# A change to a kernel

A Trainium2 kernel in raw Bass. Each change is traced through the code before it is run; then its result is given, and at the end why.

## The inputs

From the reference program:

~~~python
D_MODEL = 2048
BATCH = 1
SEQ = 256
DEPTH = 1
GRID_W = 64
NA_HEADS = 8
NA_HEAD_DIM = 128
NA_WIDTH = NA_HEADS * NA_HEAD_DIM
NA_MAX_ROWS = 8
NA_COLS = 16
S5_GROUP = 16
S5_GROUPS = 64
S5_WIDTH = S5_GROUP * S5_GROUPS
S5_STATE = 64
D_FF = 256 * (-(-8 * D_MODEL // (3 * 256)))
IN_COLS = 3 * NA_WIDTH + S5_WIDTH + 2 * D_MODEL
LN_EPS = 1e-5
DEEPNORM_ALPHA = (2.0 * DEPTH) ** 0.25
DEEPNORM_BETA = (8.0 * DEPTH) ** -0.25
kernel_name = "hybrid_natten_s5_gated_deepnorm"
_drawn_inputs = setup_inputs
def setup_inputs(seed: int = 0) -> dict:
    key = jax.random.key(seed)
    ks = jax.random.split(key, 32)
    f32 = jnp.float32
    L = DEPTH
    nrm = lambda k, shape, sc: jax.random.normal(k, shape, f32) * sc
    n = jnp.arange(S5_STATE, dtype=f32)
    return {
        "x": nrm(ks[0], (BATCH, SEQ, D_MODEL), 1.0),
        "w_in": nrm(ks[1], (L, D_MODEL, IN_COLS), D_MODEL ** -0.5),
        "b_gate": nrm(ks[2], (L, 2 * D_MODEL), 0.02),
        "na_rpb": nrm(ks[3], (L, NA_HEADS, 2 * NA_MAX_ROWS - 1, 2 * NA_COLS - 1), 0.1),
        "w_na_out": nrm(ks[4], (L, NA_WIDTH, D_MODEL), NA_WIDTH ** -0.5),
        "s5_a_re": -0.5 + nrm(ks[5], (L, 2, S5_GROUPS, S5_STATE), 0.01),
        "s5_a_im": math.pi * n + nrm(ks[6], (L, 2, S5_GROUPS, S5_STATE), 0.01),
        "s5_log_dt": jax.random.uniform(ks[7], (L, 2, S5_GROUPS), f32, math.log(1e-3), math.log(1e-1)),
        "s5_b_re": nrm(ks[8], (L, 2, S5_GROUPS, S5_STATE, S5_GROUP), (2 * S5_GROUP) ** -0.5),
        "s5_b_im": nrm(ks[9], (L, 2, S5_GROUPS, S5_STATE, S5_GROUP), (2 * S5_GROUP) ** -0.5),
        "s5_c_re": nrm(ks[10], (L, 2, S5_GROUPS, S5_GROUP, S5_STATE), (2 * S5_STATE) ** -0.5),
        "s5_c_im": nrm(ks[11], (L, 2, S5_GROUPS, S5_GROUP, S5_STATE), (2 * S5_STATE) ** -0.5),
        "s5_d": nrm(ks[12], (L, S5_GROUPS, S5_GROUP), 1.0),
        "w_glu": nrm(ks[13], (L, S5_WIDTH, S5_WIDTH), S5_WIDTH ** -0.5),
        "b_glu": nrm(ks[14], (L, S5_WIDTH), 0.02),
        "w_s5_out": nrm(ks[15], (L, S5_WIDTH, D_MODEL), S5_WIDTH ** -0.5),
        "w_out": nrm(ks[16], (L, D_MODEL, D_MODEL), DEEPNORM_BETA * D_MODEL ** -0.5),
        "ln1_g": 1.0 + nrm(ks[17], (L, D_MODEL), 0.02),
        "ln1_b": nrm(ks[18], (L, D_MODEL), 0.02),
        "w_ffn_gate": nrm(ks[19], (L, D_MODEL, D_FF), D_MODEL ** -0.5),
        "w_ffn_up": nrm(ks[20], (L, D_MODEL, D_FF), D_MODEL ** -0.5),
        "w_ffn_down": nrm(ks[21], (L, D_FF, D_MODEL), DEEPNORM_BETA * D_FF ** -0.5),
        "ln2_g": 1.0 + nrm(ks[22], (L, D_MODEL), 0.02),
        "ln2_b": nrm(ks[23], (L, D_MODEL), 0.02),
    }
def setup_inputs(seed=0):
    import zlib
    import numpy as np
    out = dict(_drawn_inputs(seed))
    spreads = {}
    factors = {'b_gate': 52.792,
     'na_rpb': 8.0,
     's5_a_re': 64.0,
     's5_a_im': 60.592,
     's5_log_dt': 62.0,
     's5_b_re': 64.0,
     's5_b_im': 64.0,
     's5_c_re': 64.0,
     's5_c_im': 64.0,
     'b_glu': 56.612,
     'ln1_g': 2.712,
     'ln1_b': 2.726,
     'ln2_g': 8.015,
     'ln2_b': 8.153}
    for name, (base, spread) in spreads.items():
        noise = np.random.default_rng([zlib.crc32(name.encode()), seed]).standard_normal(out[name].shape)
        drawn = base * np.exp(spread * noise) if base else spread * noise
        out[name] = __import__('jax').numpy.asarray(drawn.astype(out[name].dtype))
    for name, factor in factors.items():
        out[name] = (out[name] * factor).astype(out[name].dtype)
    return out
~~~

## The kernel

This version passes the check below. Parts that the changes do not touch are left out, as marked.

~~~python
from contextlib import ExitStack
import numpy as np
import concourse.bass as bass
from concourse import mybir
F32 = mybir.dt.float32
F32R = mybir.dt.float32r
I32 = mybir.dt.int32
ALU = mybir.AluOpType
ACT = mybir.ActivationFunctionType
AX = mybir.AxisListType
P = 128
T = 256
TT = T // P
D = 2048
KD = D // P
HEADS = 8
DH = 128
GRID_W = 64
ROWS = T // GRID_W
# ... lines 20 to 22 left out
SW = 1024
KS = SW // P
GROUPS = 64
# ... lines 26 to 40 left out
TILES = 8
Q = 4
NB = T // Q
AT, BT = 4, 8
BASE = 2 * AT + 2 * BT
O_AC, O_AS, O_BC, O_BS = 0, AT, 2 * AT, 2 * AT + BT
TOK = np.arange(T).reshape(NB, Q).T.reshape(-1)
# ... lines 48 to 54 left out
H_WO = H_S5O + KD
H_FF = H_WO + 4 * (KD // 2)
# ... lines 57 to 79 left out
def build(nc, wstream, xT, xtok, bc_rows, params, bias, cols, lnrows, out):
    ctx = ExitStack()
    with ctx:
# ... lines 83 to 85 left out
        def sem(name):
            return ctx.enter_context(nc.semaphore(name))
# ... lines 88 to 94 left out
        lnm = at("lnm", [P, TT, 8], F32, 73.375)
# ... lines 96 to 102 left out
        scratch = at("scratch", [P, 32, GROUPS], F32, 74)
        sq = at("sq", [P, 2, GROUPS], F32, 82)
# ... lines 105 to 109 left out
        ef = at("ef", [P, 4, TILES, NB], F32, 168)
# ... lines 111 to 113 left out
        kp = at("kp", [P, 2, Q, GROUPS], F32, 186)
        lp = at("lp", [P, 2, Q, GROUPS], F32, 188)
        r4 = at("r4", [P, GROUPS], F32, 190)
        base = at("base", [P, GROUPS, BASE], F32, 190.25)
        pt = at("pt", [P, 4, 256], F32, 196.25)
        pb = at("pb", [P, 512], F32, 128)
# ... lines 120 to 122 left out
        bcn = at("bcn", [P, 2, 2, 2, TILES, 16], F32, 202.25)
# ... lines 124 to 126 left out
        S = at("S", [P, TT, T], F32, 216.25)
# ... lines 128 to 131 left out
        hp = at("hp", [P, TT, D], F32, 162)
# ... lines 133 to 136 left out
        mrow = at("mrow", [P, TT, P], F32, 206.25)
# ... lines 138 to 140 left out
        ps = [ctx.enter_context(nc.psum_tensor(f"bank{i}", [P, 512], F32)) for i in range(8)]
        VB, YB, AB, WB = 3, 5, 6, 7
        u_dram = nc.dram_tensor("u_dram", [P, KS, T], F32, kind="Internal").ap()
# ... lines 144 to 147 left out
        uv_copied, loop_copied, res_added = sem("uv_copied"), sem("loop_copied"), sem("res_added")
# ... lines 149 to 151 left out
        col_landed, par_landed = sem("col_landed"), sem("par_landed")
        const_step = sem("const_step")
        par_step, angles_ready, par_done, tab_step = sem("par_step"), sem("angles_ready"), sem("par_done"), sem("tab_step")
        zeroed = sem("zeroed")
# ... lines 156 to 161 stand in the diff
        w_round, w_evac = sem("w_round"), sem("w_evac")
        v_staged = [sem("v_staged0"), sem("v_staged1")]
        bias_staged = [sem("bias_staged0"), sem("bias_staged1")]
        v_ready, v_read = sem("v_ready"), sem("v_read")
        tab_prod, tab_ready, e_mirror, e_ready, r_ready = (sem(n) for n in ("tab_prod", "tab_ready", "e_mirror", "e_ready", "r_ready"))
        w_formed, z_scanned, p_formed, s_ready = (sem(n) for n in ("w_formed", "z_scanned", "p_formed", "s_ready"))
# ... lines 168 to 173 left out
        glu_sig, glu_y, glu_hi, glu_lo = (sem(n) for n in ("glu_sig", "glu_y", "glu_hi", "glu_lo"))
        so_gated, mix_ready, mix_hi, mix_lo = sem("so_gated"), sem("mix_ready"), sem("mix_hi"), sem("mix_lo")
# ... lines 176 to 182 stand in the diff
        in_cross, x_cross, x_summed = sem("in_cross"), sem("x_cross"), sem("x_summed")
        g_cross, g_summed, u_cross, u_summed = (sem(n) for n in ("g_cross", "g_summed", "u_cross", "u_summed"))
        ln2_norm, ln2_gain, ln2_mul = sem("ln2_norm"), sem("ln2_gain"), sem("ln2_mul")
        ln2_turned, mrow_ready, ln2_row, ones_ready, warm_ready = (
            sem(n) for n in ("ln2_turned", "mrow_ready", "ln2_row", "ones_ready", "warm_ready"))
# ... lines 188 to 222 left out
        def _(sp):
# ... lines 224 to 232 left out
            def stage_bc(f):
                sp.dma_start(bcn[:, f % 2, :, :, :, :].rearrange("p b r t n -> p (b r t n)"), bc_rows[:, f, :]
                             ).then_inc(bc_staged[f % 2], 16)
# ... lines 236 to 304 left out
            sp.dma_start(lnrow[:, 1, 1536:D], lnrows[3:4, 1536:D].to_broadcast([P, 512])).then_inc(ln2_landed, 16)
# ... lines 306 to 311 left out
            for i in LN2_STORES:
# ... lines 313 to 317 left out
                sp.dma_start(out[t * P:(t + 1) * P, b], hp[:, t, b]).then_inc(stored, 16)
            sp.wait_ge(stored, 16 * len(LN2_STORES))
        @block.gpsimd
        def _(pool):
# ... lines 322 to 329 left out
            pool.memset(lnm[:, :, 7:8], 1.0).then_inc(ones_ready, 1)
# ... lines 331 to 353 left out
            ac, as_ = base[:, :, O_AC:O_AC + AT], base[:, :, O_AS:O_AS + AT]
            bc, bs = base[:, :, O_BC:O_BC + BT], base[:, :, O_BS:O_BS + BT]
            step(pool.memset(bc[:, :, 0:1], 1.0))
            step(pool.memset(bs[:, :, 0:1], 0.0))
            pool.wait_ge(angles_ready, 1)
            square(*(scratch[:, i, :].rearrange("p (g o) -> p g o", o=1) for i in (13, 14)))
# ... lines 360 to 366 left out
                cmul(bc[:, :, n:2 * n], bs[:, :, n:2 * n], bc[:, :, 0:n], bs[:, :, 0:n], n)
            def a_rows():
# ... lines 369 to 414 stand in the diff
                v, b = hp[:, n // 4, n % 4 * 512:n % 4 * 512 + 512], slice(n % 4 * 512, n % 4 * 512 + 512)
                pool.wait_ge(mid_ready, 2 * n + 2)
# ... lines 417 to 421 left out
            for n, i in enumerate(LN2_POOL):
                v, b = hp[:, i // 4, i % 4 * 512:i % 4 * 512 + 512], slice(i % 4 * 512, i % 4 * 512 + 512)
# ... lines 424 to 428 left out
        def _(act):
            def split_hi(m, c):
# ... lines 431 to 433 left out
                act.activation(whi[:, c % SPL, :], raw[:, c % RAW, :], ACT.Copy).then_inc(hi_ready, 1)
            def store_v(b):
                act.wait_ge(uv_copied, KS + 2 * b + 2)
                act.dma_start(v_dram[:, 512 * b:512 * b + 512].rearrange("(t p) n -> p t n", p=P), vout[:, :, :]
                              ).then_inc(v_stored[b], 16)
            def spread_b(f):
                act.wait_ge(b_formed, 2 * f + 2)
# ... lines 441 to 444 left out
                for g in range(2):
                    h = slice(64 * g, 64 * g + 64)
                    act.activation(bp[h, :, :, :, 16 * g:16 * g + 16].rearrange("p r t j n -> p (r t j) n"),
                                   pt[h, :, :].rearrange("p a (m n) -> p (a m) n", n=16), ACT.Copy).then_inc(b_spread, 1)
            def spread_c(f):
                act.wait_ge(c_formed, 2 * f + 2)
                if f == 0:
                    act.wait_ge(zeroed, 3)
                if f >= 2:
                    act.wait_ge(y_done, 2 * f - 2)
                for g in range(2):
                    h = slice(64 * g, 64 * g + 64)
                    act.activation(cp[h, f % 2, :, :, 1:Q + 1, 16 * g:16 * g + 16].rearrange("p r t j n -> p (r t) j n"),
                                   mt[h, :, :, :].rearrange("p i a (t j n) -> p (i a t) j n", j=Q, n=16), ACT.Copy
                                   ).then_inc(c_spread, 1)
            def form_c0(f):
                act.wait_ge(bc_staged[f % 2], 16 * (f // 2) + 16)
# ... lines 462 to 465 left out
                for g in range(2):
                    h = slice(64 * g, 64 * g + 64)
                    act.activation(cp[h, f % 2, :, :, 0, 16 * g:16 * g + 16].rearrange("p r t n -> p (r t) n"),
                                   bcn[h, f % 2, 1, :, :, :].rearrange("p r t n -> p (r t) n"), ACT.Copy).then_inc(c0_ready, 1)
            def decay_row(f):
# ... lines 471 to 475 left out
                act.activation(rr[:, :, 1:NB], r4[:, TILES * f:TILES * f + TILES].rearrange("p (t o) -> p t o", o=1)
                               .to_broadcast([P, TILES, NB - 1]), ACT.Copy).then_inc(r_ready, 1)
            def mirror(f):
                h = NB // 2
                act.wait_ge(tab_ready, 2 * f + 2)
                act.activation(ef[:, 0, :, 0:h], ef[:, 0, :, NB - 1:h - 1:-1], ACT.Copy).then_inc(e_mirror, 1)
                act.activation(ef[:, 2, :, 0:h], ef[:, 2, :, NB - 1:h - 1:-1], ACT.Copy, scale=-1.0).then_inc(e_mirror, 1)
                act.wait_ge(e_mirror, 2 * f + 2)
                act.activation(ef[:, 1::2, :, :].rearrange("p e t n -> p e (t n)"),
                               ef[:, 2:3, :, :].rearrange("p e t n -> p e (t n)").to_broadcast([P, 2, TILES * NB]), ACT.Copy,
                               scale=-1.0).then_inc(e_ready, 1)
            def keep_wb(f, g):
# ... lines 488 to 490 left out
                act.activation(wb[:, g % 2, 4 * (g // 2):4 * (g // 2) + 4, :].rearrange("p t n -> p (t n)"), ps[WB][:, :],
                               ACT.Copy).then_inc(w_evac, 1)
            def keep_lags(f):
# ... lines 494 to 496 left out
                act.activation(lags[:, :, :].rearrange("p m n -> p (m n)"), ps[WB][:, 0:224], ACT.Copy).then_inc(w_evac, 1)
# ... lines 498 to 501 left out
            def cross_in(t, c):
                act.wait_ge(w_used, c + 1)
                act.activation(u[:, t, :], ps[bank_of(N_U + t)][:, T:2 * T], ACT.Copy).then_inc(in_cross, 1)
            act.dma_start(scratch[:, 0:3, :], params).then_inc(par_landed, 16)
            for i in range(XP):
                act.wait_ge(x_landed[i], 16)
                act.activation(act16[:, 2 * i:2 * i + 2, 0, :], xraw[:, 2 * i:2 * i + 2, :], ACT.Copy).then_inc(x_hi, 1)
                if i < 2:
                    act.wait_ge(raw_landed[0] if i else half_landed, 16)
                    act.activation(whi[:, 0, 512 * i:512 * i + 512], raw[:, 0, 512 * i:512 * i + 512], ACT.Copy
                                   ).then_inc(hi_ready if i else half_hi, 1)
                elif i in X_TO_W and X_TO_W[i] < 3:
                    split_hi(0, X_TO_W[i])
            for c in range(3, H_LOOP):
# ... lines 516 to 520 left out
                    act.wait_ge(uv_copied, t + 1)
                    act.dma_start(u_dram[:, t, :], u[:, t, :]).then_inc(u_stored, 16)
                if c == 14:
# ... lines 524 to 533 stand in the diff
                    mirror(0)
                if c == 31:
                    keep_lags(0)
# ... lines 537 to 544 left out
            def softmax_norm(f):
                act.wait_ge(sum_inv, f + 1)
                for t in range(TT):
                    act.activation(S[:, t, :], S[:, t, :], ACT.Copy, scale=sm[:, 3, t:t + 1]).then_inc(p_ready, 1)
# ... lines 549 to 553 left out
            def pt_copy(f):
# ... lines 555 to 557 left out
                act.activation(PT[:, :, :].rearrange("p t n -> p (t n)"), ps[AB][:, :], ACT.Copy).then_inc(pt_ready, 1)
            def attn_hi(f):
                act.wait_ge(pv_done, f + 1)
                act.activation(act8a[:, f, 0, :], ps[AB][:, 0:T], ACT.Copy).then_inc(att_hi, 1)
            def loop_copy(f, o):
# ... lines 563 to 565 left out
                act.activation(loop_home(f, o), ps[bank_of(N_LOOP + o)][:, T:2 * T], ACT.Copy).then_inc(loop_cross, 1)
            for f in range(HEADS):
                for j in range(PER_F):
# ... lines 569 to 578 left out
                    if f == 0:
                        if j == 1:
                            act.wait_ge(w_used, H_V + 16)
                            act.wait_ge(v_stored[0], 16)
                            for t in range(TT):
                                act.activation(vout[:, t, :], ps[bank_of(N_V + 2 + t)][:, :], ACT.Copy).then_inc(uv_copied, 1)
# ... lines 585 to 656 left out
            def glu_split(t):
                act.wait_ge(glu_y, t + 1)
                act.activation(act8b[:, t, 0, :], u[:, t, :], ACT.Copy).then_inc(glu_hi, 1)
            def mix_split(t):
                act.wait_ge(mix_ready, t + 1)
                act.activation(act16[:, t, 0, :], ga[:, t, :], ACT.Copy).then_inc(mix_hi, 1)
            for j in range(8):
                split_hi(0, H_GLU + j)
                t = 8 + j
                act.activation(ga[:, t, :], ga[:, t, :], ACT.Sigmoid, bias=col[:, t:t + 1]).then_inc(ga_sig, 1)
# ... lines 667 to 672 left out
            for j in range(8):
# ... lines 674 to 685 left out
                for t in (2 * j, 2 * j + 1):
                    act.activation(gs[:, t, :], gs[:, t, :], ACT.Sigmoid, bias=col[:, 16 + t:17 + t]).then_inc(gs_sig, 1)
# ... lines 688 to 698 left out
            def load_sqrt(e):
                if e > 0:
                    act.wait_ge(sqrt_loaded, e)
                act.activation(lnm[:, 0, 5:6], eps1[:, :], ACT.Sqrt).then_inc(sqrt_loaded, 1)
            def mid_split_hi(n, b):
                act.wait_ge(mid_ready, n + 1)
                act.activation(mid[:, bass.ds(n, 1), 0, :], ev2[:, b:b + 1, :], ACT.Copy).then_inc(mid_hi, 1)
            def cross_gate(m, i, b, c):
                act.wait_ge(w_used, 12 * m + (H_FF + c + 1))
                act.activation(gsum[:, b, :], ps[bank_of(N_FF + 2 * i)][:, T:2 * T], ACT.Copy).then_inc(g_cross, 1)
            def cross_up(n, i, b, used):
# ... lines 710 to 712 left out
                act.activation(usum[:, b, :], ps[bank_of(N_FF + (2 * i + 1) % 6)][:, T:2 * T], ACT.Copy).then_inc(u_cross, 1)
# ... lines 714 to 718 left out
            for c in range(3):
                split_hi(0, H_FF + c)
            act.wait_ge(const_step, 2)
# ... lines 722 to 727 stand in the diff
                if g >= 2:
                    act.wait_ge(hT_lo, g - 1)
                act.activation(hT[:, g % 2, 0, :], ps[4 + g % 2][:, 0:T], ACT.Identity, scale=col[:, 40 + t:41 + t],
                               bias=col[:, 56 + t:57 + t]).then_inc(hT_f32, 1)
# ... lines 732 to 737 stand in the diff
                split_hi(0, H_FF + c)
                if c == 6:
                    cross_gate(0, 0, 0, 4)
                if c == 7:
                    gate(0, 0, 0)
                    cross_up(0, 0, 0, H_FF + 6)
# ... lines 744 to 746 left out
                if c == 9:
                    gate(1, 1, 1)
                    cross_up(1, 1, 1, H_FF + 8)
# ... lines 750 to 781 left out
            load_sqrt(1)
            act.wait_ge(ln_step, 2)
# ... lines 784 to 794 stand in the diff
                dve.wait_ge(hi_ready, 12 * m + (c + 1))
                dve.tensor_tensor(wlo[:, c % SPL, :], raw[:, c % RAW, :], whi[:, c % SPL, :].bitcast(F32), ALU.subtract
                                  ).then_inc(lo_ready, 1)
            def low(o, full, hi, s):
                dve.tensor_tensor(o, full, hi.bitcast(F32), ALU.subtract).then_inc(s, 1)
# ... lines 800 to 804 left out
            (ARE, AIM, DT, X, Y, NI, RR, EM, EX, H1, H2, SH, CH, CY, SY, KR, KI, T0, T1, T2, P0, P1) = (
                scratch[:, i, :] for i in range(22))
# ... lines 807 to 812 left out
            def reduce_exp(v):
                ts(T0, v, -87.0, 88.5, ALU.max, ALU.min)
                ts(NI, T0, 1.4426950408889634, MAGIC, ALU.mult, ALU.add)
                ts(NI, NI, MAGIC, None, ALU.subtract)
                stt(RR, NI, -LN2_HI, T0, ALU.mult, ALU.add)
                stt(RR, NI, -LN2_LO, RR, ALU.mult, ALU.add)
            def exp_poly(part):
                if part == 0:
                    ts(P0, RR, EXP_C[-1], None, ALU.mult)
                for c in EXP_C[-2:1:-1] if part == 0 else EXP_C[1::-1]:
                    stt(P0, P0, c, RR, ALU.add, ALU.mult)
                if part == 1:
                    stt(P0, P0, 1.0, RR, ALU.add, ALU.mult)
# ... lines 826 to 832 left out
            def angles():
                ts(NI, Y, 1.0 / (2 * np.pi), MAGIC, ALU.mult, ALU.add)
                ts(NI, NI, MAGIC, None, ALU.subtract)
                for c in TWO_PI:
                    stt(Y, NI, -c, Y, ALU.mult, ALU.add)
                ts(H1, Y, 0.5, None, ALU.mult)
                tt(H2, H1, H1, ALU.mult)
            def sines():
                ts(P0, H2, SIN_C[-1], None, ALU.mult)
                for c in SIN_C[-2::-1]:
                    stt(P0, P0, c, H2, ALU.add, ALU.mult)
                stt(SH, P0, 1.0, H1, ALU.add, ALU.mult)
            def cosines():
                ts(P0, H2, COS_C[-1], None, ALU.mult)
                for c in COS_C[-2::-1]:
                    stt(P0, P0, c, H2, ALU.add, ALU.mult)
                ts(CH, P0, 1.0, None, ALU.add)
            def whole_angles():
# ... lines 851 to 857 stand in the diff
                               for i in range(2))
            def gains(part):
                if part == 0:
                    tt(lp[:, :, 0, :], pair(13), scratch[:, 8:9, :].to_broadcast([P, 2, GROUPS]), ALU.mult)
                    tt(H1, EM, CY, ALU.mult)
# ... lines 863 to 865 left out
                    tt(T2, T0, T1, ALU.add)
                    step(dve.reciprocal(T2, T2))
                else:
                    tt(pair(17), pair(9), pair(0), ALU.mult)
                    tt(pair(20), pair(9), scratch[:, 1::-1, :], ALU.mult)
                    tt(KR, T0, T1, ALU.add)
                    tt(KI, P0, P1, ALU.subtract)
                    tt(pair(15), pair(15), scratch[:, 19:20, :].to_broadcast([P, 2, GROUPS]), ALU.mult)
            def powers(part):
# ... lines 875 to 893 left out
                else:
                    a, b = prods(3)
                    d = part - 3
                    half = lambda v: v.rearrange("p n (f d q) -> p n f d q", d=2, q=4)[:, :, :, d, :]
# ... lines 898 to 903 left out
            def form_c(f, r):
                wide = lambda v: v.rearrange("p (t j n) -> p t j n", j=Q, n=16)
                lo, hi = (mt[:, i, :, :].rearrange("p a n -> p (a n)") for i in range(2))
                cr, ci = (bcn[:, f % 2, 1, i, :, :].rearrange("p t (o n) -> p t o n", o=1).to_broadcast([P, TILES, Q, 16])
                          for i in range(2))
                lr, li = (lp[:, i, :, TILES * f:TILES * f + TILES].rearrange("p j (t o) -> p t j o", o=1)
                          .to_broadcast([P, TILES, Q, 16]) for i in range(2))
                n = 4 * f + 2 * r
                if r == 0:
                    dve.wait_ge(bc_staged[f % 2], 16 * (f // 2) + 16)
                    if f >= 1:
                        dve.wait_ge(s_ready, 2 * f)
                    dve.tensor_tensor(wide(lo), cr, lr, ALU.mult).then_inc(c_prod, 1)
                    dve.tensor_tensor(wide(hi), ci, li, ALU.mult).then_inc(c_prod, 1)
                    dve.wait_ge(c_prod, n + 2)
                    dve.tensor_tensor(lo, lo, hi, ALU.subtract).then_inc(c_formed, 1)
                else:
                    dve.wait_ge(c_formed, 2 * f + 1)
                    dve.tensor_tensor(wide(hi), cr, li, ALU.mult).then_inc(c_prod, 1)
# ... lines 923 to 969 stand in the diff
                    powers(j - 15)
                elif j in (18, 19, 20):
                    powers(j - 16)
            dve.memset(S[:, :, :], 0.0).then_inc(warm_ready, 1)
            for i in range(XP):
                dve.wait_ge(x_hi, i + 1)
                low(act16[:, 2 * i:2 * i + 2, 1, :], xraw[:, 2 * i:2 * i + 2, :], act16[:, 2 * i:2 * i + 2, 0, :], x_lo)
                if i < 2:
# ... lines 978 to 986 stand in the diff
                split_lo(0, j)
                if j in U_EVAC:
# ... lines 989 to 991 left out
                parameters(j)
            for j in range(LAG, 16):
# ... lines 994 to 1002 stand in the diff
                        dve.tensor_copy(vout[:, t, :], ps[bank_of(N_V + t)][:, :]).then_inc(uv_copied, 1)
            swapped = lambda v: v[:, ::-1, :]
            def scan(f, d):
                i = 2 * f + d
                v = ps[VB + d][:, :].rearrange("p (c n) -> p c n", c=2)
                e = ef[:, :, 4 * d:4 * d + 4, :].rearrange("p e t n -> p e (t n)")
                z = sb[:, d, :, :]
                dve.wait_ge(c_spread, 2 * f + 2)
                if i > 0:
                    dve.wait_ge(s_ready, i)
                dve.wait_ge(e_ready, f + 1)
                dve.wait_ge(v_ready, i + 1)
                dve.tensor_tensor(mt[:, 0, :, :], v, e[:, 0:1, :].to_broadcast([P, 2, 4 * NB]), ALU.mult).then_inc(v_read, 1)
# ... lines 1016 to 1025 left out
            def turn_back(f, d):
# ... lines 1027 to 1030 left out
                dve.tensor_tensor(mt[:, 0, :, :], z, e[:, 0:1, :].to_broadcast([P, 2, 4 * NB]), ALU.mult).then_inc(p_formed, 1)
                dve.tensor_tensor(mt[:, 1, :, :], swapped(z), e[:, 2:4, :], ALU.mult).then_inc(p_formed, 1)
                dve.wait_ge(p_formed, 2 * i + 2)
                dve.tensor_tensor(z, mt[:, 0, :, :], mt[:, 1, :, :], ALU.add).then_inc(s_ready, 1)
# ... lines 1035 to 1060 left out
            for f in range(HEADS):
                for j in range(PER_F):
# ... lines 1063 to 1068 stand in the diff
                        turn_back(f, j // 2 - 1)
                    if j == (10 if f < HEADS - 1 else 8):
# ... lines 1071 to 1075 left out
                    if f + 1 < KS and j in (5, 7):
# ... lines 1077 to 1150 left out
            def residual(n, h, t, b):
# ... lines 1152 to 1156 left out
                dve.scalar_tensor_tensor(out=v, in0=v, scalar=ALPHA, in1=ps[bank_of(n)][:, :], op0=ALU.mult, op1=ALU.add
                                         ).then_inc(res_added, 1)
# ... lines 1159 to 1164 left out
            def moments():
                dve.wait_ge(stat_ready, 8)
                for t in range(TT):
                    dve.bn_aggr(lnm[:, t, 0:2], stats[:, t, :, :].rearrange("p a b -> p (a b)")).then_inc(var_ready, 1)
                dve.wait_ge(var_ready, TT)
                dve.wait_ge(sd_ready, 1)
                dve.reciprocal(lnm[:, :, 2:3], lnm[:, :, 4:5]).then_inc(ln_step, 1)
                dve.wait_ge(ln_step, 1)
                dve.scalar_tensor_tensor(out=lnm[:, :, 3:4], in0=lnm[:, :, 0:1], scalar=-1.0, in1=lnm[:, :, 2:3],
                                         op0=ALU.mult, op1=ALU.mult).then_inc(ln_step, 1)
                dve.wait_ge(ln_step, 2)
            def variance(t):
                dve.wait_ge(stat_ready, 15 + t)
                dve.bn_aggr(lnm[:, t, 0:2], stats[:, t, :, :].rearrange("p a b -> p (a b)")).then_inc(var_ready, 1)
            def scale_shift(t):
                dve.wait_ge(sd_ready, 2 + t)
                dve.reciprocal(lnm[:, t, 2:3], lnm[:, t, 4:5]).then_inc(ln_step, 1)
                dve.wait_ge(ln_step, 3 + 2 * t)
                dve.scalar_tensor_tensor(out=lnm[:, t, 6:7], in0=lnm[:, t, 0:1], scalar=-1.0, in1=lnm[:, t, 2:3],
                                         op0=ALU.mult, op1=ALU.mult).then_inc(ln_step, 1)
            for j in range(32):
                split_lo(0, H_WO + j)
# ... lines 1187 to 1192 left out
                if j % 8 == 1 and j > 8:
                    for t in range(TT):
                        b = j // 8 - 1
                        residual(N_WO + 2 * b + t, H_WO + 8 * b + 7, t, b)
            split_lo(0, H_FF)
            for t in range(TT):
# ... lines 1199 to 1207 stand in the diff
                if g > 1:
                    dve.wait_ge(hT_lo, g - 1)
                dve.tensor_scalar(hT[:, g % 2, 1, :], ps[6 + g % 2][:, 0:T], col[:, 40 + t:41 + t], col[:, 56 + t:57 + t],
                                  ALU.mult, ALU.add).then_inc(hT_odd, 1)
# ... lines 1212 to 1215 left out
            for g in range(8):
                if g < 7:
                    gain_odd(g + 1)
                dve.wait_ge(hT_hi, g + 1)
# ... lines 1220 to 1229 stand in the diff
                        split_lo(m, H_FF + 4 * i + q)
                        if q == 1:
# ... lines 1232 to 1297 left out
        def _(pe):
# ... lines 1299 to 1311 left out
            def prod_b(c, act, k0, banks, start, stop, rows_apart=False):
                s = c % SPL
                for n in range(2 * TT):
                    t, i = (n // 2, n % 2) if rows_apart else (n % 2, n // 2)
                    hi, lo = (w[:, s, i * 512:(i + 1) * 512] for w in (whi, wlo))
# ... lines 1317 to 1333 left out
            def keep_busy(bank, count):
                for i in range(count):
                    pe.matmul(bank[:, 0:T], S[:, 0, 0:P], S[:, 0, :], start=True, stop=True)
# ... lines 1337 to 1385 left out
            def s5_out(f, d):
# ... lines 1387 to 1397 left out
                for j in range(Q):
                    for r in range(2):
                        for q in range(4):
                            s = sb[:, d, r, q * NB:q * NB + NB - 1]
                            lo = j * NB + (0 if d else 1)
# ... lines 1403 to 1473 left out
            for j in range(24):
# ... lines 1475 to 1477 left out
                if j == 3:
                    pe.wait_ge(v_read, 4 * KS)
                if j == 5:
                    pe.wait_ge(w_evac, W_ROUNDS * KS)
# ... lines 1482 to 1485 left out
            for j in range(KD):
                wait_bank(N_S5O + j)
                wait_split(0, H_S5O + j)
                if j == 0:
                    pe.wait_ge(glu_lo, KS)
                prod_w(0, H_S5O + j, act8b, 0, 8, ps[bank_of(N_S5O + j)], True, True)
            for j in range(32):
# ... lines 1493 to 1496 left out
                wait_split(0, H_WO + j)
                if j < 8:
# ... lines 1499 to 1505 stand in the diff
                    pe.wait_ge(hT_f32, g - 1)
                    pe.wait_ge(hT_odd, g - 1)
                for e in range(2):
                    for t in range(TT):
                        mm = pe.transpose(ps[4 + 2 * e + g % 2][:, t * P:(t + 1) * P],
                                          hp[:, t, (2 * g + e) * P:(2 * g + e + 1) * P], ident[:, :])
# ... lines 1512 to 1517 left out
            pe.wait_ge(res_added, 6)
            keep_busy(ps[0], 9)
            for g in range(3):
                h_rows(g)
            for c, (o, h) in enumerate(FF_ORDER):
                if h == 0:
                    wait_bank(N_FF + o)
                wait_split(0, H_FF + c)
# ... lines 1526 to 1529 left out
            def ff(m, count=3):
                for i in range(count):
                    for q in range(4):
# ... lines 1533 to 1535 left out
                        wait_split(m, H_FF + 4 * i + q)
                        prod_w(m, H_FF + 4 * i + q, act16, 8 * (q % 2), 8, ps[bank_of(n)], q % 2 == 0, q % 2 == 1)
# ... lines 1538 to 1550 left out
                       j == 4 * (KF // 2) - 1)
            def turn_shift(t):
                pe.wait_ge(ln_step, 4 + 2 * t)
# ... lines 1554 to 1561 stand in the diff
                    turn_shift(1)
                pe.wait_ge(mrow_ready, t + 1)
                pe.matmul(ps[LN2_BANKS[n]][:, :], mrow[0:2, t, :], lnrow[0:2, 1, b], start=True, stop=True).then_inc(ln2_row, 1)
def kernel(**inputs):
# ... lines 1566 to 1595 left out
    bias = np.full((HEADS, 2, GRID_W, TT, ROWS, GRID_W), -1e30, np.float32)
# ... lines 1597 to 1602 left out
    bias = bias.transpose(0, 3, 1, 2, 4, 5).reshape(HEADS, T, T)[:, TOK][:, :, TOK]
    bias = bias.reshape(HEADS, TT, P, T).transpose(0, 2, 1, 3).reshape(HEADS, P, TT * T)
# ... lines 1605 to 1618 left out
~~~

## The check

Each version is built for the chip and then run in the instruction-level simulator with its race detector on. The run must end, and the outputs must be finite and agree with the reference within bounds. A version can fail by a data race, a semaphore race, a deadlock, NaN or inf, wrong values, a read of memory that it has not written, or a refusal by the build. The simulator fills memory that was never written with NaN and refuses most reads of bytes that still belong to an earlier tile.

## Change 1, to the kernel above

~~~diff
--- before.py
+++ after.py
@@ -156,6 +156,7 @@
         v_stored = [sem("v_stored0"), sem("v_stored1")]
         u_stored, u4_staged = sem("u_stored"), [sem("u4_staged0"), sem("u4_staged1")]
         bc_staged = [sem("bc_staged0"), sem("bc_staged1")]
+        base_ready = sem("base_ready")
         bp_prod, b_formed, b_spread = sem("bp_prod"), sem("b_formed"), sem("b_spread")
         c_prod, c_formed, c_spread, c0_ready = sem("c_prod"), sem("c_formed"), sem("c_spread"), sem("c0_ready")
         lags_kept, lags_stored, tb_staged = sem("lags_kept"), sem("lags_stored"), sem("tb_staged")
@@ -176,7 +177,7 @@
         xtok_landed, ln1_landed, ln2_landed = sem("xtok_landed"), sem("ln1_landed"), sem("ln2_landed")
         stat_ready, sqrt_loaded, var_ready, sd_ready, ln_step, norm_ready = (
             sem(n) for n in ("stat_ready", "sqrt_loaded", "var_ready", "sd_ready", "ln_step", "norm_ready"))
-        hT_odd = sem("hT_odd")
+        hT_odd, norm_second = sem("hT_odd"), sem("norm_second")
         hT_psum, hT_f32, hT_hi, hT_lo, h_step = (sem(n) for n in ("hT_psum", "hT_f32", "hT_hi", "hT_lo", "h_step"))
         g_silu, mid_ready, mid_hi, mid_lo = (sem(n) for n in ("g_silu", "mid_ready", "mid_hi", "mid_lo"))
         loop_cross = sem("loop_cross")
@@ -369,46 +370,8 @@
                 for n in (1, 2):
                     square(*q1)
                     cmul(ac[:, :, n:2 * n], as_[:, :, n:2 * n], ac[:, :, 0:n], as_[:, :, 0:n], n)
-            def form_b(f):
-                wide = lambda v: v.rearrange("p (t n m) -> p t n m", n=Q, m=16)
-                lo, hi = (pt[:, 2 * i:2 * i + 2, :].rearrange("p a n -> p (a n)") for i in range(2))
-                br, bi = (bcn[:, f % 2, 0, r, :, :].rearrange("p t (o n) -> p t o n", o=1).to_broadcast([P, TILES, Q, 16])
-                          for r in range(2))
-                kr, ki = (kp[:, r, :, TILES * f:TILES * f + TILES].rearrange("p j (t o) -> p t j o", o=1)
-                          .to_broadcast([P, TILES, Q, 16]) for r in range(2))
-                pool.wait_ge(bc_staged[f % 2], 16 * (f // 2) + 16)
-                pool.wait_ge(tab_ready, 2 * f)
-                pool.tensor_tensor(wide(lo), br, kr, ALU.mult).then_inc(bp_prod, 1)
-                pool.tensor_tensor(wide(hi), bi, ki, ALU.mult).then_inc(bp_prod, 1)
-                pool.wait_ge(bp_prod, 4 * f + 2)
-                pool.tensor_tensor(lo, lo, hi, ALU.add).then_inc(b_formed, 1)
-                pool.wait_ge(b_formed, 2 * f + 1)
-                pool.tensor_tensor(wide(hi), br, ki, ALU.mult).then_inc(bp_prod, 1)
-                pool.tensor_tensor(wide(pb[:, :]), bi, kr, ALU.mult).then_inc(bp_prod, 1)
-                pool.wait_ge(bp_prod, 4 * f + 4)
-                pool.tensor_tensor(hi, hi, pb[:, :], ALU.subtract).then_inc(b_formed, 1)
-            def table(f):
-                t = [pt[:, i, :].rearrange("p (t a b) -> p t a b", a=AT, b=BT) for i in range(4)]
-                rows = base[:, TILES * f:TILES * f + TILES, :]
-                a_c, a_s = (rows[:, :, o:o + AT].rearrange("p t (a o) -> p t a o", o=1).to_broadcast([P, TILES, AT, BT])
-                            for o in (O_AC, O_AS))
-                b_c, b_s = (rows[:, :, o:o + BT].rearrange("p t (o b) -> p t o b", o=1).to_broadcast([P, TILES, AT, BT])
-                            for o in (O_BC, O_BS))
-                pool.wait_ge(b_formed, 2 * f + 2)
-                pool.wait_ge(b_spread, 2 * f + 2)
-                for i, (a, b) in enumerate(((a_c, b_c), (a_s, b_s), (a_s, b_c), (a_c, b_s))):
-                    pool.tensor_tensor(t[i], a, b, ALU.mult).then_inc(tab_prod, 1)
-                pool.wait_ge(tab_prod, 4 * f + 4)
-                if f > 0:
-                    pool.wait_ge(s_ready, 2 * f)
-                half = [pt[:, i, :].rearrange("p (t n) -> p t n", t=TILES) for i in range(4)]
-                pool.tensor_tensor(ef[:, 0, :, NB // 2:NB], half[0], half[1], ALU.subtract).then_inc(tab_ready, 1)
-                pool.tensor_tensor(ef[:, 2, :, NB // 2:NB], half[2], half[3], ALU.add).then_inc(tab_ready, 1)
             a_rows()
-            for f in range(KS):
-                table(f)
-                if f + 1 < KS:
-                    form_b(f + 1)
+            pool.memset(sq[:, 0, :], 0.0).then_inc(base_ready, 1)
             pool.wait_ge(ln1_landed, 32)
             pool.wait_ge(hT_psum, 8)
             for n in range(8):
@@ -524,10 +487,10 @@
                     form_c0(0)
                 if c == 24:
                     spread_b(0)
-                if c == 26:
-                    spread_c(0)
                 if c in (27, 28, 29, 30):
                     keep_wb(0, c - 27)
+                if c == 29:
+                    spread_c(0)
                 if c == 28:
                     decay_row(0)
                 if c == 30:
@@ -722,6 +685,12 @@
             load_sqrt(0)
             act.wait_ge(var_ready, 2)
             act.activation(lnm[:, :, 4:5], lnm[:, :, 1:2], ACT.Sqrt, bias=eps1[:, :]).then_inc(sd_ready, 1)
+            def normalise_second(b):
+                v = hp[:, 1, b * 512:(b + 1) * 512]
+                act.activation(v, v, ACT.Identity, scale=lnm[:, 1, 2:3], bias=lnm[:, 1, 3:4]).then_inc(norm_second, 1)
+            act.wait_ge(ln_step, 2)
+            normalise_second(0)
+            normalise_second(1)
             for g in range(8):
                 t = 2 * g
                 act.wait_ge(hT_psum, g + 1)
@@ -732,6 +701,8 @@
                 act.wait_ge(hT_f32, g + 1)
                 act.wait_ge(hT_odd, g + 1)
                 act.activation(act16[:, 2 * g:2 * g + 2, 0, :], hT[:, g % 2, :, :], ACT.Copy).then_inc(hT_hi, 1)
+                if g < 2:
+                    normalise_second(2 + g)
                 if g == 5:
                     split_hi(0, H_FF + 3)
             for c in range(4, 12):
@@ -784,11 +755,12 @@
             for t in range(TT):
                 act.wait_ge(var_ready, 3 + t)
                 act.activation(lnm[:, t, 4:5], lnm[:, t, 1:2], ACT.Sqrt, bias=eps1[:, :]).then_inc(sd_ready, 1)
+            for t in range(TT):
+                act.wait_ge(ln2_turned, t + 1)
+                act.activation(mrow[0:2, t, :], ps[4][0:2, t * P:(t + 1) * P], ACT.Copy).then_inc(mrow_ready, 1)
                 act.wait_ge(ln_step, 4 + 2 * t)
                 v = hp[:, t, 1536:D]
                 act.activation(v, v, ACT.Identity, scale=lnm[:, t, 2:3], bias=lnm[:, t, 6:7]).then_inc(ln2_norm, 1)
-                act.wait_ge(ln2_turned, t + 1)
-                act.activation(mrow[0:2, t, :], ps[4][0:2, t * P:(t + 1) * P], ACT.Copy).then_inc(mrow_ready, 1)
         @block.vector
         def _(dve):
             def split_lo(m, c):
@@ -851,7 +823,7 @@
                 stt(SY, SH, 2.0, CH, ALU.mult, ALU.mult)
                 stt(P1, SH, -2.0, SH, ALU.mult, ALU.mult)
                 ts(CY, P1, 1.0, None, ALU.add)
-                dve.tensor_copy(T0, CY).then_inc(angles_ready, 1)
+                dve.tensor_copy(scratch[:, 30, :], CY).then_inc(angles_ready, 1)
             pair = lambda i: scratch[:, i:i + 2, :]
             both_ways = lambda v, n: v.rearrange("p (r o) g -> p r o g", o=1).to_broadcast([P, 2, n, GROUPS])
             prods = lambda n: (scratch[:, 17 + i * 2 * n:17 + (i + 1) * 2 * n, :].rearrange("p (r n) g -> p r n g", r=2)
@@ -923,47 +895,71 @@
                     dve.tensor_tensor(wide(mc[:, :]), ci, lr, ALU.mult).then_inc(c_prod, 1)
                     dve.wait_ge(c_prod, n + 2)
                     dve.tensor_tensor(hi, hi, mc[:, :], ALU.add).then_inc(c_formed, 1)
-            def form_b0(r):
+            def form_b(f, r):
                 wide = lambda v: v.rearrange("p (t n m) -> p t n m", n=Q, m=16)
                 lo, hi = (pt[:, 2 * i:2 * i + 2, :].rearrange("p a n -> p (a n)") for i in range(2))
-                br, bi = (bcn[:, 0, 0, i, :, :].rearrange("p t (o n) -> p t o n", o=1).to_broadcast([P, TILES, Q, 16])
+                br, bi = (bcn[:, f % 2, 0, i, :, :].rearrange("p t (o n) -> p t o n", o=1).to_broadcast([P, TILES, Q, 16])
                           for i in range(2))
-                kr, ki = (kp[:, i, :, 0:TILES].rearrange("p j (t o) -> p t j o", o=1)
+                kr, ki = (kp[:, i, :, TILES * f:TILES * f + TILES].rearrange("p j (t o) -> p t j o", o=1)
                           .to_broadcast([P, TILES, Q, 16]) for i in range(2))
                 if r == 0:
-                    dve.wait_ge(bc_staged[0], 16)
+                    dve.wait_ge(bc_staged[f % 2], 16 * (f // 2) + 16)
+                    if f > 0:
+                        dve.wait_ge(tab_ready, 2 * f)
                     dve.tensor_tensor(wide(lo), br, kr, ALU.mult).then_inc(bp_prod, 1)
                     dve.tensor_tensor(wide(hi), bi, ki, ALU.mult).then_inc(bp_prod, 1)
-                    dve.wait_ge(bp_prod, 2)
+                    dve.wait_ge(bp_prod, 4 * f + 2)
                     dve.tensor_tensor(lo, lo, hi, ALU.add).then_inc(b_formed, 1)
                 else:
-                    dve.wait_ge(b_formed, 1)
+                    dve.wait_ge(b_formed, 2 * f + 1)
                     dve.tensor_tensor(wide(hi), br, ki, ALU.mult).then_inc(bp_prod, 1)
                     dve.tensor_tensor(wide(pb[:, :]), bi, kr, ALU.mult).then_inc(bp_prod, 1)
-                    dve.wait_ge(bp_prod, 4)
+                    dve.wait_ge(bp_prod, 4 * f + 4)
                     dve.tensor_tensor(hi, hi, pb[:, :], ALU.subtract).then_inc(b_formed, 1)
+            def table(f):
+                t = [pt[:, i, :].rearrange("p (t a b) -> p t a b", a=AT, b=BT) for i in range(4)]
+                rows = base[:, TILES * f:TILES * f + TILES, :]
+                a_c, a_s = (rows[:, :, o:o + AT].rearrange("p t (a o) -> p t a o", o=1).to_broadcast([P, TILES, AT, BT])
+                            for o in (O_AC, O_AS))
+                b_c, b_s = (rows[:, :, o:o + BT].rearrange("p t (o b) -> p t o b", o=1).to_broadcast([P, TILES, AT, BT])
+                            for o in (O_BC, O_BS))
+                if f == 0:
+                    dve.wait_ge(base_ready, 1)
+                dve.wait_ge(b_spread, 2 * f + 2)
+                for i, (a, b) in enumerate(((a_c, b_c), (a_s, b_s), (a_s, b_c), (a_c, b_s))):
+                    dve.tensor_tensor(t[i], a, b, ALU.mult).then_inc(tab_prod, 1)
+                dve.wait_ge(tab_prod, 4 * f + 4)
+                if f > 0:
+                    dve.wait_ge(s_ready, 2 * f)
+                half = [pt[:, i, :].rearrange("p (t n) -> p t n", t=TILES) for i in range(4)]
+                dve.tensor_tensor(ef[:, 0, :, NB // 2:NB], half[0], half[1], ALU.subtract).then_inc(tab_ready, 1)
+                dve.tensor_tensor(ef[:, 2, :, NB // 2:NB], half[2], half[3], ALU.add).then_inc(tab_ready, 1)
             def parameters(j):
                 if j == 3:
+                    dve.wait_ge(par_landed, 16)
+                    reduce_exp(DT)
+                elif j == 4:
                     exp_poly(0)
                     exp_poly(1)
-                elif j == 4:
+                elif j == 5:
                     exp_out(None, DT)
                     tt(X, ARE, DT, ALU.mult)
                     tt(Y, AIM, DT, ALU.mult)
-                elif j == 5:
+                elif j == 6:
+                    angles()
+                elif j == 7:
+                    sines()
+                elif j == 8:
+                    cosines()
+                elif j == 9:
+                    whole_angles()
+                elif j == 10:
                     reduce_exp(X)
-                elif j in (6, 7):
-                    exp_poly(j - 6)
-                elif j == 8:
+                elif j == 11:
+                    exp_poly(0)
+                elif j == 12:
+                    exp_poly(1)
                     exp_out(EM, EX)
-                elif j == 9:
-                    angles()
-                elif j == 10:
-                    sines()
-                elif j == 11:
-                    cosines()
-                elif j == 12:
-                    whole_angles()
                 elif j in (13, 14):
                     gains(j - 13)
                 elif j in (15, 16):
@@ -978,9 +974,6 @@
                     b = slice(512 * i, 512 * i + 512)
                     dve.wait_ge(hi_ready if i else half_hi, 1)
                     low(wlo[:, 0, b], raw[:, 0, b], whi[:, 0, b], lo_ready if i else half_lo)
-                    if i == 0:
-                        dve.wait_ge(par_landed, 16)
-                        reduce_exp(DT)
                 elif i in X_TO_W and X_TO_W[i] < 3:
                     split_lo(0, X_TO_W[i])
             for j in range(3, H_V + LAG):
@@ -994,9 +987,13 @@
                 split_lo(0, H_V + j)
                 parameters(H_V + j)
                 if j in (5, 6):
-                    form_b0(j - 5)
+                    form_b(0, j - 5)
                 if j in (7, 9):
                     form_c(0, (j - 7) // 2)
+                if j == 12:
+                    table(0)
+                if j == 15:
+                    form_b(1, 0)
                 if j == 8 + LAG:
                     dve.wait_ge(w_used, H_V + 8)
                     for t in range(TT):
@@ -1063,6 +1060,12 @@
                     split_lo(0, H_LOOP + PER_F * f + j)
                     if j == 4 and f > 0:
                         attn_low(f - 1)
+                    if j == 0 and f + 1 < KS:
+                        form_b(f + 1, 1)
+                    if j == 9 and f + 1 < KS:
+                        table(f + 1)
+                    if j == 11 and f + 2 < KS:
+                        form_b(f + 2, 0)
                     if j in (1, 3):
                         scan(f, j // 2)
                     if j in (2, 4):
@@ -1199,9 +1202,8 @@
                 residual(N_WO + 6 + t, H_WO + 31, t, 3)
             moments()
             def normalise(b):
-                for t in range(TT):
-                    v = hp[:, t, b * 512:(b + 1) * 512]
-                    dve.tensor_scalar(v, v, lnm[:, t, 2:3], lnm[:, t, 3:4], ALU.mult, ALU.add).then_inc(norm_ready, 1)
+                v = hp[:, 0, b * 512:(b + 1) * 512]
+                dve.tensor_scalar(v, v, lnm[:, 0, 2:3], lnm[:, 0, 3:4], ALU.mult, ALU.add).then_inc(norm_ready, 1)
             def gain_odd(g):
                 t = 2 * g + 1
                 dve.wait_ge(hT_psum, g + 1)
@@ -1220,10 +1222,8 @@
                 low(act16[:, 2 * g:2 * g + 2, 1, :], hT[:, g % 2, :, :], act16[:, 2 * g:2 * g + 2, 0, :], hT_lo)
                 if g == 0:
                     normalise(3)
-                if g in (1, 3):
-                    split_lo(0, H_FF + 1 + g // 2)
-                if g == 5:
-                    split_lo(0, H_FF + 3)
+                if g in (3, 4, 6):
+                    split_lo(0, H_FF + 1 + (g - 2) // 2)
             def ff(m, p, count=3):
                 for i in range(count):
                     for q in range(4):
@@ -1499,7 +1499,8 @@
                     pe.wait_ge(mix_lo, 2 * j + 2)
                 prod_b(H_WO + j, act16, 2 * (j % 8), [ps[bank_of(n)], ps[bank_of(n + 1)]], j % 8 == 0, j % 8 == 7, j == 31)
             def h_rows(g):
-                pe.wait_ge(norm_ready, 2 * (g // 2) + 2)
+                pe.wait_ge(norm_ready, g // 2 + 1)
+                pe.wait_ge(norm_second, g // 2 + 1)
                 if g < 2:
                     pe.wait_ge(res_added, 8)
                 else:
@@ -1554,8 +1555,10 @@
                 pe.transpose(ps[4][0:2, t * P:(t + 1) * P], lnm[:, t, 6:8], ident[:, :]).then_inc(ln2_turned, 1)
             pe.wait_ge(ones_ready, 1)
             pe.wait_ge(ln2_landed, 48)
-            pe.wait_ge(res_added, 15)
+            pe.wait_ge(res_added, 14)
+            keep_busy(ps[3], 4)
             turn_shift(0)
+            keep_busy(ps[3], 1)
             for n, i in enumerate(LN2_DVE):
                 t, b = i // 4, slice(i % 4 * 512, i % 4 * 512 + 512)
                 if n == 2:
~~~

### Trace

1. The diff, hunk by hunk.
 - New semaphores `base_ready` and `norm_second`.
 - GpSimd loses `form_b` and `table`. It gains `memset(sq[:, 0, :])` with `base_ready`.
 - ScalarE: `spread_c(0)` moves from c==26 to c==29. It normalises the `hp[:, 1]` blocks, counted by `norm_second`. In the LN2 tail, both square roots come before the `mrow` copies.
 - VectorE: the `angles_ready` copy goes to scratch slot 30, and `form_b(f, r)` and `table(f)` arrive. Parameters are reordered, with angles before `reduce_exp(X)`. `normalise` covers t=0 only, and `split_lo` moves to g in (3, 4, 6).
 - TensorE: `h_rows` waits on two semaphores. The tail waits `res_added` 14 and adds `keep_busy(ps[3], ...)`.

2. Slot 30. `reduce_exp` writes T0, slot 17, and now follows `whole_angles`, so the copy needs another home. Scratch has 32 slots of 256 B, 8 KiB from 74 to 82, so slot 30 is in bounds. Could `prods` reach it? `prods(3)` covers 17 to 28. `prods(4)` would end at slot 32, past the tensor, so it cannot occur. Slot 30 stays clear of the printed users.

3. Parameter order. `angles` uses NI, Y, H1, H2; sines and cosines use P0, SH, CH; `whole_angles` leaves SY, P1, CY. Then `reduce_exp(X)` writes T0, NI, RR, and `exp_poly` writes P0. X is written at j==5 and not touched before j==10. CY (13), SY (14), EM (7) and EX (8) are distinct. Could a value left in P1 be lost before `gains`? That depends on the bodies of `exp_out` and the middle of `gains`, which are left out; no printed line overwrites P1. `par_landed` is now waited at j==3 before DT is read, and the DMA is issued early by ScalarE.

4. `base_ready`. The old table read `base` with no wait of its own after `a_rows`, on GpSimd. The Trainium skill's GPSIMD page says the Q7 cores are not ordered by program order. Does the memset's increment cover the last `cmul`? The helper bodies are left out; they carry the `step` pattern. VectorE waits `base_ready` 1 at f==0 before reading `base`. GpSimd needs `angles_ready` from chunk 9, and the powers end at chunk 20, well ahead of `table(0)` at H_V+12. No printed line makes a cycle.

5. Counts for `form_b` and `table`. f=0: the parts come at H_V+5 and H_V+6, giving `bp_prod` 4 and `b_formed` 2. `table(0)` at H_V+12 gives `tab_prod` 4 and `tab_ready` 2. `form_b(1, 0)` at j==15 waits `tab_ready` 2, then `bp_prod` 6, and `b_formed` becomes 3. Round 0 j==0: part 1 waits `b_formed` 3 and `bp_prod` 8, leaving `b_formed` 4. j==9: `table(1)` waits `b_spread` 4 and `s_ready` 2. j==11: `form_b(2, 0)` waits `tab_ready` 4. Round 3: `form_b(4, 1)` has `b_formed` 9 before it and waits `bp_prod` 20; `table(4)` waits `s_ready` 8. Round 6: `form_b(7, 1)` and `table(7)`, with no f+2. Round 7 has nothing. All eight are formed once and in order, and each of these semaphores has one incrementing engine.

6. Does `pt` get overwritten early? `table` waits `b_spread` 2f+2, which ScalarE raises only after `b_formed` 2f+2, so dropping the `b_formed` wait loses nothing. `form_b(f+1, 0)` waits both `tab_ready` increments, whose instructions read `pt`. `ef` is overwritten after `s_ready` 2f, after both turn-backs of the earlier round. `pb` is written only after the previous `b_formed` pair was consumed.

7. Can `table(f+1)` at j==9 deadlock? Its b_spread needs `b_formed` 2f+4, available at j==0, and `s_ready` 2f+2 comes from earlier VectorE turn-backs, the second at j==4. ScalarE's placement of `spread_b` and `mirror` inside the round is left out. For f=0 the printed order is safe: `spread_b(0)` c==24, table by chunk H_V+12, `mirror(0)` c==30.

8. `spread_c(0)` at c==29 comes after `keep_wb(0, 2)` and before `keep_lags(0)` at c==31. It needs `c_formed` 2 from H_V+9. Reading `mt` before the scan holds, because `scan` waits `c_spread` 2.

9. `normalise_second`. `ln_step` 2 follows `moments`, which waits on all statistics, so every `hp[:, 1]` residual and statistic is finished. ScalarE raises `norm_second` to 2 before the loop, 3 after g=0 and 4 after g=1. `h_rows(g)` needs g//2+1: 1 at g=0, 2 at g=2, 3 at g=4, 4 at g=6. ScalarE at g=1 needs `hT_psum` 2, already issuable. `norm_ready` also counts four. GpSimd waits `hT_psum` 8, which includes all transposes and both normalisations.

10. `split_lo` indices: g=3 gives 1, g=4 gives 2, g=6 gives 3; none skipped. Does this cycle with TensorE? At g=3, `gain_odd(4)` needs `hT_psum` 5; g=4 needs 6, g=6 needs 8. Chunk 0 with h==0 consumes act16 tiles 0 to 7, so `hT_lo` reaches 8 = 4 groups of two tensors, and that group itself follows `gain_odd(4)`.

11. Correction to step 10: `low` runs once per g and covers two tiles, so `hT_lo` is 4 after g=3, not 8. The conclusion stands: TensorE must issue row 4 to finish chunk 0, so split 1 is reachable. Rows 5 and 7 must be issued ahead of chunks 2 and 3; those TensorE lines are left out. The old code needed row 6 before chunk 3, so the margin shrinks by one row.

12. Tail on ScalarE. sqrt(1) waits `var_ready` 4 before `mrow` 0. `variance(1)` needs `stat_ready` 16; it would cycle only if VectorE consumed an LN2 row before it, and that call order is left out. `scale_shift(0)` needs `sd_ready` 2, already given. `ln2_turned` and `ln_step` values are unchanged, and TensorE's `turn_shift(1)` comes after its wait on `mrow_ready` 1, so bank 4 is not written while being copied.

13. Tail on TensorE. `turn_shift(0)` still waits `ln_step` 4, which follows `stat_ready` 15 and so the fifteenth residual. `keep_busy(ps[3], 4)` may start at `res_added` 14. It collides only if bank 3 belongs to residual 15 or 16; the bank map is left out. The PSUM page of the Trainium skill makes such an overlap an error, so this is the riskiest new access. S is still the warm-up operand, as in the earlier `keep_busy(ps[0], 9)`.

14. Forecast. Every printed count closes, the moved blocks keep one writer per semaphore, and dropped waits are covered transitively. The riskiest access is the write to bank 3, held by `pe.wait_ge(res_added, 14)`. Next come the later `split_lo` positions and the earlier sqrt(1). No printed line yields a fault, so a pass is expected, with a deadlock or a bank race as the remaining risks.

Verdict before the run: it passes the check (chance of passing: 75 in 100).

### Result

The version passed the check. It also gave the right result on a Trainium2 chip.

## Why change 1 passed

A near version failed with a data race:

~~~text
RaceCondition: Single-core race (core 0)
WRITE(scratch_64) without proper synchronization with prior op WRITE(scratch_64) which is DVE instruction #65, but this WRITE is only synchronized with DVE instructions through #64.
Prior Instruction I-3177 : DVE TensorCopy wait:S[par_step]>=40 out=[dt.float32@scratch_64_set+1088:[[2048, 128], [1, 64]]] in=[dt.float32@scratch_64_set+832:[[2048, 128], [1, 64]]]  update:S[angles_ready]++1
[cut]
~~~

From that version to this one:

~~~diff
--- before.py
+++ after.py
@@ -824,5 +824,5 @@
                 stt(P1, SH, -2.0, SH, ALU.mult, ALU.mult)
                 ts(CY, P1, 1.0, None, ALU.add)
-                dve.tensor_copy(T0, CY).then_inc(angles_ready, 1)
+                dve.tensor_copy(scratch[:, 30, :], CY).then_inc(angles_ready, 1)
             pair = lambda i: scratch[:, i:i + 2, :]
             both_ways = lambda v, n: v.rearrange("p (r o) g -> p r o g", o=1).to_broadcast([P, 2, n, GROUPS])
~~~

The easiest place to break is T0. `parameters` now runs `whole_angles()` at `j == 9` and `reduce_exp(X)` at `j == 10`. `reduce_exp` begins with `ts(T0, v, -87.0, 88.5, ALU.max, ALU.min)`. The closing copy of `whole_angles` raises `angles_ready`, which only GpSimd is printed as waiting on. The message shows VectorE's own chain on `par_step`, which therefore does not cover that copy.

In the near version the copy wrote T0. Its output offset 1088 divided by 64 is slot 17, T0, and its input 832 is slot 13, CY. The message names this copy as the prior op, VectorE instruction #65, and says the later write is synchronized only through #64. The later instruction is not named; likely it is the first `ts` of `reduce_exp(X)`.

The line `dve.tensor_copy(scratch[:, 30, :], CY).then_inc(angles_ready, 1)` removes the shared bytes. `scratch` has 32 slots, the names end at 21, and `prods(3)` ends at 28. GpSimd reads slots 13 and 14, so the copy serves as the completion signal.

The rule, from the message, is that two VectorE writes of the same bytes need synchronization even on one engine. In the kernel before the change `gains(0)` followed the copy; what covered its T0 write stands in left-out lines.

The trace in hindsight. Step 2 decided it: it saw that `reduce_exp` now follows `whole_angles` and writes slot 17. It did not say why that races, namely that the copy counts on `angles_ready` and not on the `par_step` chain. Step 14 ranked bank 3 as the riskiest access instead, while the near run failed at T0. Step 10's count of `hT_lo` was false, and step 11 already corrected it; 

Steps 3, 4, 7, 11, 12 and 13 rested partly on left-out lines. The result settles their doubts for this version: the hidden helper bodies, the `spread_b` and `mirror` placement, the later low splits, `variance(1)` and the owner of bank 3 caused no failure in the check, and the chip result was right.

To carry over. When reordering same-engine stages that share a scratch slot, check whether the last write before the new neighbour counts on the semaphore that the neighbour waits on; a copy used only as a signal to another engine may lie outside that chain.
